# A change to a kernel

A Trainium2 kernel in Tile for eight cores. Each change is traced through the code before it is run; then its result is given, and at the end why.

## The inputs

From the reference program:

~~~python
D_MODEL = 2048
BATCH = 1
SEQ = 256
DEPTH = 1
GRID_W = 64
NA_HEAD_DIM = 64
NA_WIDTH = D_MODEL // 2
NA_HEADS = NA_WIDTH // NA_HEAD_DIM
NA_WIN_ROWS = 8
NA_WIN_COLS = 16
HG_KEY_DIM = 128
HG_VAL_DIM = 128
HG_WIDTH = D_MODEL // 2
HG_HEADS = HG_WIDTH // HG_VAL_DIM
HG_KEY_WIDTH = HG_HEADS * HG_KEY_DIM
HG_CHUNK = 64
N_BRANCHES = 2
NORM_EPS = 1e-6
IN_COLS = 4 * NA_WIDTH + 3 * HG_KEY_WIDTH + 2 * HG_WIDTH + N_BRANCHES * D_MODEL
kernel_name = "hybrid_natten_hgrn2_gated_merge_encoder"
_drawn_inputs = setup_float32
def setup_float32(seed: int = 0) -> dict:
    key = jax.random.key(0)
    ks = jax.random.split(key, 11)
    f32 = jnp.float32
    nrm = lambda k, s: jax.random.normal(k, s, f32)
    x = nrm(ks[0], (BATCH, SEQ, D_MODEL))
    norm_pre_w = 1.0 + 0.02 * nrm(ks[1], (DEPTH, D_MODEL))
    w_in = nrm(ks[2], (DEPTH, D_MODEL, IN_COLS)) * D_MODEL ** -0.5
    b_gate = 0.02 * nrm(ks[3], (DEPTH, N_BRANCHES * D_MODEL))
    na_rel_bias = 0.1 * nrm(ks[4], (DEPTH, NA_HEADS, 2 * NA_WIN_ROWS - 1, 2 * NA_WIN_COLS - 1))
    hg_lb_logits = 0.5 * nrm(ks[5], (DEPTH + 1, 2, HG_KEY_WIDTH))
    hg_norm_w = 1.0 + 0.02 * nrm(ks[6], (DEPTH, HG_WIDTH))
    w_branch = nrm(ks[7], (DEPTH, NA_WIDTH + HG_WIDTH, D_MODEL)) * NA_WIDTH ** -0.5
    w_out = nrm(ks[8], (DEPTH, D_MODEL, D_MODEL)) * D_MODEL ** -0.5
    norm_post_w = 1.0 + 0.02 * nrm(ks[9], (DEPTH, D_MODEL))
    return {"x": x, "norm_pre_w": norm_pre_w, "w_in": w_in, "b_gate": b_gate,
            "na_rel_bias": na_rel_bias, "hg_lb_logits": hg_lb_logits, "hg_norm_w": hg_norm_w,
            "w_branch": w_branch, "w_out": w_out, "norm_post_w": norm_post_w}
def setup_float32(seed=0):
    import zlib
    import numpy as np
    out = dict(_drawn_inputs(seed))
    spreads = {}
    factors = {'b_gate': 8.0, 'na_rel_bias': 12.269, 'hg_norm_w': 11.446, 'norm_post_w': 11.275}
    for name, (base, spread) in spreads.items():
        noise = np.random.default_rng([zlib.crc32(name.encode()), seed]).standard_normal(out[name].shape)
        drawn = base * np.exp(spread * noise) if base else spread * noise
        out[name] = __import__('jax').numpy.asarray(drawn.astype(out[name].dtype))
    for name, factor in factors.items():
        out[name] = (out[name] * factor).astype(out[name].dtype)
    return out
def setup_inputs():
    return {k: jnp.asarray(v).astype(jnp.bfloat16) for k, v in setup_float32(0).items()}
~~~

## The kernel

This version passes the check below.

~~~python
from contextlib import ExitStack
import concourse.bass as bass
import concourse.tile as tile
from concourse import mybir
BF = mybir.dt.bfloat16
F32 = mybir.dt.float32
I8 = mybir.dt.int8
ACT = mybir.ActivationFunctionType
ALU = mybir.AluOpType
AX = mybir.AxisListType
GROUP = [list(range(8))]
ALL8 = ("core_a", "core_b", "hbm")
T = 256
D = 2048
KC = 16
EPS = 1e-6
CLAMP = -40.0
def input_shard_spec():
    return {
        "na_rel_bias": (None, ALL8, None, None),
        "hg_lb_logits": (None, None, ALL8),
        "hg_norm_w": (None, ALL8),
        "w_branch": (None, None, ALL8),
        "w_out": (None, None, ALL8),
        "norm_post_w": (None, ALL8),
    }
def kernel(tc, ins, outs):
    nc = tc.nc
    V, S, G, PE, SP = nc.vector, nc.scalar, nc.gpsimd, nc.tensor, nc.sync
    x, w_in = ins["x"], ins["w_in"]
    out = outs[0]
    PSUM = bass.MemoryType.PSUM
    with tc.tile_pool(name="sb", bufs=1) as sb, tc.tile_pool(name="wk", bufs=2) as wk, tc.tile_pool(
        name="ps", bufs=2, space=PSUM
    ) as ps, tc.tile_pool(name="pg", bufs=2, space=PSUM) as pgp, ExitStack() as sched:
        ptx = ExitStack()
        ptp = ptx.enter_context(tc.tile_pool(name="pt", bufs=1, space=PSUM))
        pools, turns = [ps], [0]
        def bank(dt=F32):
            p = pools[turns[0] // 2 % len(pools)]
            turns[0] += 1
            return p.tile([128, 512 if dt == F32 else 1024], dt, name="bank", tag="bank")
        def gbank():
            return pgp.tile([128, 512], F32, name="gbank", tag="gbank")
        def lbank():
            return plp.tile([128, 512], F32, name="lbank", tag="lbank")
        sched.enter_context(tc.manual_schedule())
        epst = sb.tile([128, 1], F32, name="epst")
        G.memset(epst[:], EPS)
        one1 = sb.tile([128, 1], F32, name="one1")
        G.memset(one1[:], 1.0)
        def rsqrt(dst, src, scale):
            S.activation(out=dst, in_=src, func=ACT.Ln, scale=scale, bias=epst[:, 0:1])
            S.activation(out=dst, in_=dst, func=ACT.Exp, scale=-0.5)
        zz = sb.tile([128, 512], BF, name="zz")
        V.memset(zz[:], 0.0)
        xs = [[sb.tile([128, 1024], BF, name=f"xs{tt}{h}") for h in range(2)] for tt in range(2)]
        vec = sb.tile([KC, 128], BF, name="vec")
        vec2 = sb.tile([5, 128], BF, name="vec2")
        S.dma_start(out=vec[:], in_=ins["norm_pre_w"][0, :].rearrange("(k p) -> k p", p=128))
        for h in range(2):
            for tt in range(2):
                (SP, S)[h].dma_start(out=xs[tt][h][:], in_=x[0, tt * 128 : (tt + 1) * 128, h * 1024 : (h + 1) * 1024])
        S.preload_act_table_set("natural_log_exp_and_others")
        pid = SP.partition_id()
        vpid = V.partition_id()
        def split(name, n):
            return [sb.tile([128, KC // 2, n], BF, name=f"{name}{h}") for h in range(2)]
        def of(t):
            return lambda k: t[k // 8][:, k % 8, :]
        def load_cols(t, base, parts=(0, 1)):
            n = t[0].shape[2]
            for h in parts:
                SP.dma_start(
                    out=t[h][:],
                    in_=w_in[0, h * 1024 : (h + 1) * 1024, bass.ds(pid * n + base, n)].rearrange("(k p) c -> p k c", p=128),
                )
        def load_full(t, src, order=(0, 1)):
            for h in order:
                SP.dma_start(out=t[h][:], in_=src[0, h * 1024 : (h + 1) * 1024, :].rearrange("(k p) c -> p k c", p=128))
        def hold(*tiles):
            for t in tiles:
                G.memset(t[:, 0, 0:1], 0.0)
        def load_sec(w, base):
            for j in range(4):
                SP.dma_start(
                    out=w[j][:],
                    in_=w_in[0, bass.ds((pid % 2) * 1024, 1024), bass.ds((pid // 2) * 1024 + (base + j * 256), 256)].rearrange("(k p) c -> p k c", p=128),
                )
        (t_hz,) = (split(n, 128) for n in ("w_hz",))
        w_hg = [sb.tile([128, 8, 256], BF, name=f"w_hg{j}") for j in range(4)]
        w_na = [sb.tile([128, 8, 256], BF, name=f"w_na{j}") for j in range(4)]
        t_gb = w_hg[0:2]
        t_wb, t_wo = (split(n, 256) for n in ("wb", "wo"))
        t_ga = [sb.tile([128, n, 256], BF, name=f"w_ga{n}{i}") for i, n in enumerate((4, 4, 8))]
        w_hz, w_gb, wb, wo = (of(t) for t in (t_hz, t_gb, t_wb, t_wo))
        w_ga = lambda k: t_ga[k // 4][:, k % 4, :] if k < 8 else t_ga[2][:, k - 8, :]
        def load_ga(i, k0, n):
            SP.dma_start(out=t_ga[i][:], in_=w_in[0, k0 * 128 : (k0 + n) * 128, bass.ds(pid * 256 + 9216, 256)].rearrange("(k p) c -> p k c", p=128))
        load_ga(0, 0, 4)
        load_ga(1, 4, 4)
        SP.dma_start(out=vec2[0:4, :], in_=ins["hg_lb_logits"][:, :, :].rearrange("l d p -> (l d) p"))
        SP.dma_start(out=vec2[4:5, :], in_=ins["hg_norm_w"][:, :])
        load_sec(w_hg, 4096)
        load_sec(w_na, 0)
        ident = sb.tile([128, 128], BF, name="ident")
        G.memset(ident[:], 1.0)
        G.affine_select(out=ident[:], in_=ident[:], pattern=[[-1, 128]], compare_op=ALU.is_equal, fill=0.0, base=0, channel_multiplier=1)
        scs = sb.tile([128, 8], F32, name="scs")
        G.memset(scs[:], 1.0)
        G.memset(scs[:, 0:2], 0.125)
        scl = sb.tile([128, 1], F32, name="scl")
        V.tensor_copy(scl[:], scs[:, bass.ds(vpid, 1)])
        oEa = [sb.tile([128, 8, 128], BF, name=f"oEa{tt}") for tt in range(2)]
        oEb = [sb.tile([128, 8, 128], BF, name=f"oEb{tt}") for tt in range(2)]
        yE = [[sb.tile([128, 8, 128], BF, name=f"yE{tt}{c}") for c in range(2)] for tt in range(2)]
        zE = [[sb.tile([128, 8, 128], BF, name=f"zE{tt}{n}") for n in range(2)] for tt in range(2)]
        sE = [sb.tile([128, 8, 2], BF, name=f"sE{tt}") for tt in range(2)]
        ra = sb.tile([128, 8, T], BF, name="ra")
        rah = sb.tile([128, 8, T], BF, name="rah")
        bufs = oEa + oEb + yE[0] + yE[1] + zE[0] + zE[1] + sE + [ra, rah]
        cc = sched.enter_context(tc.collective(replica_groups=GROUP, shared_outs=[t[:] for t in bufs], sems=len(bufs)))
        used = []
        def gather(dst, src, **pat):
            sem = cc.sems[len(used)]
            used.append(sem)
            inc = cc.remote_dma_broadcast_einops(dst, src, remote_sem=sem, **(pat or {"repeat": "R p f -> S p R f"}))
            cc.wait_inc(sem, inc, acquire=[dst])
        ones = sb.tile([128, 128], BF, name="ones")
        G.memset(ones[:], 1.0)
        z16 = sb.tile([128, 2, 2, T], BF, name="z16")
        G.memset(z16[:], 0.0)
        lf1 = sb.tile([128, 2, 32], F32, name="lf1")
        lf2 = sb.tile([128, 2, 32], F32, name="lf2")
        G.memset(lf1[:], 0.0)
        G.memset(lf2[:], 0.0)
        qz = sb.tile([128, 2, T], BF, name="qz")
        G.memset(qz[:], 0.0)
        mf = sb.tile([128, 2, 2, 16], I8, name="mf")
        mb = sb.tile([128, 2, 2, 16], I8, name="mb")
        for m_, sgn in ((mf, 1), (mb, -1)):
            G.memset(m_[:], 1)
            for b in range(4):
                blk = m_[32 * b : 32 * b + 32, :, :, :]
                G.affine_select(out=blk, in_=blk, pattern=[[0, 2], [16 * sgn, 2], [sgn, 16]], compare_op=ALU.is_ge, fill=0.0, base=0, channel_multiplier=-sgn)
                if sgn == 1:
                    G.affine_select(out=blk, in_=blk, pattern=[[0, 2], [-16, 2], [0, 16]], compare_op=ALU.is_ge, fill=0.0, base=0, channel_multiplier=1)
                else:
                    G.affine_select(out=blk, in_=blk, pattern=[[0, 2], [16, 2], [0, 16]], compare_op=ALU.is_ge, fill=0.0, base=15, channel_multiplier=-1)
        flip = sb.tile([128, 128], BF, name="flip")
        G.memset(flip[:], 0.0)
        for p0 in (0, 64):
            G.memset(flip[p0 : p0 + 64, p0 : p0 + 64], 1.0)
            G.affine_select(out=flip[p0 : p0 + 64, p0 : p0 + 64], in_=flip[p0 : p0 + 64, p0 : p0 + 64], pattern=[[1, 64]], compare_op=ALU.is_equal, fill=0.0, base=-63, channel_multiplier=1)
        mk = sb.tile([128, 6, 64], BF, name="mk")
        G.memset(mk[:], 0.0)
        for p0 in (0, 64):
            lo, hi = mk[p0 : p0 + 64, :, 0:48], mk[p0 : p0 + 64, :, 16:64]
            G.affine_select(out=lo, in_=lo, pattern=[[0, 6], [1, 48]], compare_op=ALU.is_ge, fill=-1e30, base=-55, channel_multiplier=1)
            G.affine_select(out=hi, in_=hi, pattern=[[0, 6], [-1, 48]], compare_op=ALU.is_ge, fill=-1e30, base=54, channel_multiplier=-1)
        xT = sb.tile([128, KC, T], BF, name="xT")
        ss = sb.tile([128, 2, 4], F32, name="ss")
        rs = sb.tile([128, 2], F32, name="rs")
        vecf = sb.tile([128, KC], F32, name="vecf")
        npwf = vecf
        pwm = bank()
        for _ in range(5):
            PE.matmul(pwm[:], lhsT=zz[:, 0:128], rhs=zz[:], start=True, stop=True)
        V.memset(ss[:], 0.0)
        junk = [sb.tile([128, 1024], BF, name=f"junk{e}") for e in range(2)]
        def sq_s(tt, h, j, c0=0, c1=1024):
            S.activation(out=junk[0][:, c0:c1], in_=xs[tt][h][:, c0:c1], func=ACT.Square, accum_out=ss[:, tt, j : j + 1])
        def sq_v(tt, h, j, c0=0, c1=1024):
            V.scalar_tensor_tensor(out=junk[1][:, c0:c1], in0=xs[tt][h][:, c0:c1], scalar=1.0, in1=xs[tt][h][:, c0:c1], op0=ALU.mult, op1=ALU.mult, accum_out=ss[:, tt, j : j + 1])
        pnw = bank(BF)
        pts = [ptp.tile([128, 4, T], BF, name=f"pt{b}") for b in range(4)]
        def xpose(tt, b):
            for kk in range(4):
                k = b % 2 * 4 + kk
                PE.transpose(pts[b][:, kk, tt * 128 : tt * 128 + 128], xs[tt][b // 2][:, k * 128 : (k + 1) * 128], ident[:])
        def xevac_v(b):
            V.tensor_tensor(out=xT[:, b * 4 : b * 4 + 4, :], in0=pts[b][:], in1=vecf[:, b * 4 : b * 4 + 4].unsqueeze(2).to_broadcast([128, 4, T]), op=ALU.mult)
        def xevac_s(b):
            for kk in range(4):
                k = b * 4 + kk
                S.activation(out=xT[:, k, :], in_=pts[b][:, kk, :], func=ACT.Copy, scale=vecf[:, k : k + 1])
        xTh = sb.tile([128, 8, T], BF, name="xTh")
        def xhalf(b):
            V.tensor_copy(xTh[:, b * 4 : b * 4 + 4, :], xT[:, bass.ds((vpid % 2) * 8 + b * 4, 4), :])
        PE.transpose(pnw[:, 0:KC], vec[:], ident[0:KC, 0:KC])
        V.tensor_copy(vecf[:, 0:KC], pnw[:, 0:KC])
        xpose(0, 0)
        xpose(0, 1)
        for tt, b in ((1, 0), (1, 1), (0, 2), (0, 3), (1, 2), (1, 3)):
            xpose(tt, b)
        dl = sb.tile([128, 2, 2], F32, name="dl")
        sq_s(0, 0, 0)
        sq_v(1, 0, 0, 0, 512)
        sq_s(1, 0, 2, 512, 1024)
        xevac_v(0)
        xevac_s(1)
        xevac_v(2)
        xevac_s(3)
        xhalf(0)
        sq_s(1, 1, 1)
        sq_v(0, 1, 1, 0, 512)
        rrow = sb.tile([128, T], F32, name="rrow")
        def times_rrow(dst, src, n, E=V):
            E.tensor_tensor(out=dst, in0=src, in1=bass.AP(tensor=rrow[:].tensor, offset=rrow[:].offset, ap=[list(rrow[:].ap[0]), [0, n], [1, T]]), op=ALU.mult)
        def rrow_mm():
            pr = bank()
            for tt in range(2):
                for e in range(2):
                    PE.matmul(pr[:, tt * 128 : tt * 128 + 128], lhsT=ones[:], rhs=dg[:, tt, e, :], start=(e == 0), stop=(e == 1))
            S.copy(rrow[:], pr[:, 0:T])
        def projT(dst, w, k0=0, k1=KC):
            for k in range(k0, k1):
                PE.matmul(dst, lhsT=w(k), rhs=xT[:, k, :], start=(k == 0), stop=(k == KC - 1))
        def sec_mm(w, j, rhs, p, ks=None):
            for k, dd in [(k, dd) for k in ks for dd in range(2)] if ks else [(k, dd) for dd in range(2) for k in range(8)]:
                PE.matmul(p[dd], lhsT=w[j][:, k, dd * 128 : dd * 128 + 128], rhs=rhs[:, k, :], start=(k == 0), stop=(k == 7))
        def two(split=False):
            p = bank()
            return [p[:, 0:T], bank()[:, 0:T] if split else p[:, T : 2 * T]]
        ph = sb.tile([128, 8, T], BF, name="ph")
        xTn = sb.tile([128, 8, T], BF, name="xTn")
        gt = sb.tile([128, 2, 2, T], F32, name="gt")
        def gate_mm(pg, c, wg, h):
            for k in range(4 * h, 4 * h + 4):
                PE.matmul(pg[:, 0:T], lhsT=wg(k)[:, c * 128 : c * 128 + 128], rhs=xT[:, k, :], start=(k == 0), stop=(k == KC - 1))
        def gate_pre(b, c, pg):
            V.tensor_tensor(out=gt[:, b, c, :], in0=pg[:, 0:T], in1=rrow[:], op=ALU.mult)
        def gate_tanh(b, c):
            S.activation(out=gt[:, b, c, :], in_=gt[:, b, c, :], func=ACT.Tanh, scale=0.5, bias=bgf[:, 2 * b + c : 2 * b + c + 1])
        pga = [gbank(), gbank()]
        for q in range(2):
            for c in range(2):
                gate_mm(pga[c], c, w_ga, q)
        pnw2 = bank(BF)
        PE.transpose(pnw2[:, 0:5], vec2[:], ident[0:5, 0:5])
        vecg = sb.tile([128, 5], F32, name="vecg")
        V.tensor_copy(vecg[:], pnw2[:, 0:5])
        xhalf(1)
        sq_v(0, 1, 2, 512, 1024)
        V.tensor_reduce(out=rs[:], in_=ss[:], axis=AX.X, op=ALU.add)
        rsqrt(rs[:], rs[:], 1.0 / D)
        dg = sb.tile([128, 2, 2, 128], BF, name="dg")
        S.activation(out=dg[:, 0, 0, :], in_=ident[:], func=ACT.Copy, scale=rs[:, 0:1])
        V.tensor_scalar(out=dg[:, 1, 0, :], in0=ident[:], scalar1=rs[:, 1:2], scalar2=None, op0=ALU.mult)
        for tt in (1, 0):
            V.scalar_tensor_tensor(out=dg[:, tt, 1, :], in0=ident[:], scalar=rs[:, tt : tt + 1], in1=dg[:, tt, 0, :], op0=ALU.mult, op1=ALU.subtract)
        V.tensor_tensor(out=dl[:, 0, :], in0=vecg[:, 2:4], in1=vecg[:, 0:2], op=ALU.subtract)
        V.tensor_tensor(out=dl[:, 1, :], in0=vecg[:, 0:2], in1=vecg[:, 2:4], op=ALU.subtract)
        S.activation(out=dl[:], in_=dl[:], func=ACT.Exp)
        lb2 = sb.tile([128, 2, 2], F32, name="lb2")
        V.tensor_scalar(out=lb2[:], in0=dl[:], scalar1=1.0, scalar2=None, op0=ALU.add)
        V.reciprocal(out=lb2[:], in_=lb2[:])
        lnol = sb.tile([128, 2], F32, name="lnol")
        S.activation(out=lnol[:], in_=lb2[:, 1, :], func=ACT.Ln)
        p0 = two(True)
        sec_mm(w_hg, 0, xTh, p0, range(8))
        ptx.close()
        pools.append(sched.enter_context(tc.tile_pool(name="pm", bufs=2, space=PSUM)))
        turns[0] = 2
        plp = sched.enter_context(tc.tile_pool(name="pl", bufs=2, space=PSUM))
        rrow_mm()
        for j in range(4):
            p = two(j == 3) if j else p0
            if j:
                sec_mm(w_hg, j, xTh, p)
            for dd in range(2):
                times_rrow(ph[:, 2 * j + dd : 2 * j + dd + 1, :], p[dd].unsqueeze(1), 1)
            if j == 0:
                times_rrow(xTn[:, 0:4, :], xTh[:, 0:4, :], 4)
                times_rrow(xTn[:, 4:8, :], xTh[:, 4:8, :], 4, G)
        gather(rah[:], ph[:], rearrange="R p s f -> s p R f")
        hold(t_ga[2])
        load_ga(2, 8, 8)
        NBW = 5 * 31 + 64
        nbx = sb.tile([128, 2, NBW], BF, name="nbx")
        nb = sb.tile([128, 2, 6, 64], BF, name="nb")
        for r in range(2):
            SP.dma_start(
                out=nbx[r * 64 : r * 64 + 64, :, :],
                in_=bass.AP(tensor=ins["na_rel_bias"], offset=(5 - r) * 31 - 48, ap=[[1, 64], [465, 2], [1, NBW]]),
            )
        bg = sb.tile([4, 128], BF, name="bg")
        for b in range(2):
            SP.dma_start(out=bg[2 * b : 2 * b + 2, :], in_=ins["b_gate"][0, bass.ds(pid * 256 + 2048 * b, 256)].rearrange("(c p) -> c p", p=128))
        load_cols(t_hz, 8192)
        load_cols(t_gb, 9216 + 2048, (0,))
        qk = sb.tile([128, 3, T], F32, name="qk")
        ZW = 264
        Z = sb.tile([128, 2, ZW], F32, name="Z")
        V.memset(Z[:, :, 0:1], 0.0)
        zt = Z[:]
        fst = [None, None]
        rahs = rah[:].rearrange("p (s m) t -> p s m t", m=2)
        def forget_a(d):
            fl = wk.tile([128, T], F32, name="fl")
            fst[d] = fl
            V.tensor_tensor(out=fl[:], in0=rahs[:, 1 + d, 0, :], in1=rahs[:, 1 + d, 1, :], op=ALU.add)
            V.tensor_scalar(out=fl[:], in0=fl[:], scalar1=CLAMP, scalar2=None, op0=ALU.max)
        def forget_b():
            es = [[wk.tile([128, T], F32, name=f"e{i}") for i in range(3)] for d in range(2)]
            for d in range(2):
                S.activation(out=es[d][0][:], in_=fst[d][:], func=ACT.Exp, scale=-1.0)
            for d in range(2):
                e, l1, l2 = es[d]
                S.activation(out=l1[:], in_=e[:], func=ACT.Ln, bias=one1[:, 0:1])
                S.activation(out=l2[:], in_=e[:], func=ACT.Ln, scale=lb2[:, 0, d : d + 1], bias=one1[:, 0:1])
                V.tensor_tensor_scan(out=Z[:, d, 1 : 1 + T], data0=l2[:], data1=l1[:], initial=0.0, op0=ALU.add, op1=ALU.subtract)
                G.tensor_tensor(out=fst[d][:], in0=fst[d][:], in1=l1[:], op=ALU.add)
            for d in range(2):
                S.activation(out=qk[:, 2 * d, :], in_=fst[d][:], func=ACT.Exp, scale=-1.0, bias=lnol[:, d : d + 1])
        def zap(off, dims):
            return bass.AP(tensor=zt.tensor, offset=zt.offset + off, ap=[list(zt.ap[0])] + dims)
        def rel(dst, blk, ref):
            n = T // blk
            V.tensor_tensor(
                out=dst.rearrange("p d (n b) -> p d n b", b=blk),
                in0=zap(1, [[ZW - 1, 2], [blk, n], [1, blk]]),
                in1=zap(ref, [[ZW, 2], [blk, n], [0, blk]]),
                op=ALU.subtract)
        lvl, dvs = {}, {}
        def level_a(B):
            level_rel(B)
            level_exp(B)
        def level_rel(B):
            dv = sb.tile([128, 2, T], F32, name=f"dv{B}")
            dvs[B] = dv
            rel(dv[:], 2 * B, B)
        zn = sb.tile([128, 2, 1], F32, name="zn")
        def level_top():
            dv = sb.tile([128, 2, T], F32, name="dv128")
            dvs[128] = dv
            for d in range(2):
                y = 1 - d
                S.activation(out=dv[:, d, 0:128], in_=Z[:, d, y : y + 128], func=ACT.Exp, scale=-1.0, bias=Z[:, d, 128:129])
                S.activation(out=dv[:, d, 128:256], in_=Z[:, d, y + 128 : y + 256], func=ACT.Exp, bias=zn[:, d, :])
        def level_exp(B):
            dvv = dvs[B][:].rearrange("p d (n h b) -> p (d n) h b", h=2, b=B)
            S.activation(out=dvv[:, :, 0, :], in_=dvv[:, :, 0, :], func=ACT.Exp, scale=-1.0)
            S.activation(out=dvv[:, :, 1, :], in_=dvv[:, :, 1, :], func=ACT.Exp, scale=1.0)
        def level_b(B):
            dv5 = dvs[B][:].rearrange("p d (n h b) -> p d n h b", h=2, b=B)
            q5 = qk[:].rearrange("p d (n h b) -> p d n h b", h=2, b=B)
            if B > 16:
                L = sb.tile([128, 2, T], BF, name=f"L{B}")
                L5 = L[:].rearrange("p d (n h b) -> p d n h b", h=2, b=B)
                V.tensor_tensor(out=L5[:, :, :, 0, :], in0=dv5[:, :, :, 0, :], in1=q5[:, 0:2, :, 0, :], op=ALU.mult)
                G.tensor_tensor(out=L5[:, :, :, 1, :], in0=dv5[:, :, :, 1, :], in1=q5[:, 1:3, :, 1, :], op=ALU.mult)
                lvl[B] = L
            else:
                zv = z16[:].rearrange("p d w (n h b) -> p d w n h b", h=2, b=16)
                for d in range(2):
                    V.tensor_tensor(out=zv[:, d, d, :, 0, :], in0=dv5[:, d, :, 0, :], in1=q5[:, d, :, 0, :], op=ALU.mult)
                    G.tensor_tensor(out=zv[:, d, 1 - d, :, 1, :], in0=dv5[:, d, :, 1, :], in1=q5[:, d + 1, :, 1, :], op=ALU.mult)
        def level_mm(B):
            L = lvl[B]
            for n in range(T // (2 * B)):
                lo, mid, hi = n * 2 * B, n * 2 * B + B, (n + 1) * 2 * B
                for d in range(2):
                    s0, s1 = (lo, mid) if d == 0 else (mid, hi)
                    t0, t1 = (mid, hi) if d == 0 else (lo, mid)
                    PE.matmul(ppv[s0 % 128 : s0 % 128 + B, s0 // 128, t0:t1], lhsT=L[:, d, s0:s1], rhs=L[:, d, t0:t1], start=True, stop=True)
        pa = sb.tile([128, 8, T], BF, name="pa")
        def na_mm(j, engines):
            p = two(j == 3)
            sec_mm(w_na, j, xTn, p)
            for dd, e in enumerate(engines):
                if e == "s":
                    S.activation(out=pa[:, 2 * j + dd, :], in_=p[dd], func=ACT.Copy, scale=scl[:, 0:1])
                else:
                    V.tensor_scalar(out=pa[:, 2 * j + dd, :], in0=p[dd], scalar1=scl[:, 0:1], scalar2=None, op0=ALU.mult)
        def turn(dst, r4):
            for kt in range(2):
                for m in range(2):
                    PE.matmul(dst[:, kt * 128 : kt * 128 + 128], lhsT=r4[:, m, kt * 128 : kt * 128 + 128], rhs=ident[:], start=(m == 0), stop=(m == 1))
        na_mm(0, "ss")
        for d in range(2):
            forget_a(d)
        na_mm(1, "vv")
        forget_b()
        na_mm(2, "vs")
        for h in range(2):
            G.tensor_tensor(
                out=nb[:, h, :, :], in0=bass.AP(tensor=nbx[:].tensor, offset=nbx[:].offset + h * NBW, ap=[list(nbx[:].ap[0]), [31, 6], [1, 64]]),
                in1=mk[:], op=ALU.add)
        level_rel(64)
        V.tensor_scalar(out=zn[:], in0=Z[:, :, 128:129], scalar1=-1.0, scalar2=None, op0=ALU.mult)
        V.tensor_tensor(out=qk[:, 1, :], in0=rahs[:, 0, 0, :], in1=rahs[:, 0, 1, :], op=ALU.add)
        na_mm(3, "sv")
        level_top()
        level_rel(32)
        gather(ra[:], pa[:], rearrange="R p s f -> s p R f")
        hold(t_gb[1])
        load_cols(t_gb, 9216 + 2048, (1,))
        load_full(t_wb, ins["w_branch"])
        wpost = sb.tile([128, 256], BF, name="wpost")
        SP.dma_start(out=wpost[:], in_=bass.AP(tensor=ins["norm_post_w"], offset=0, ap=[[0, 128], [1, 256]]))
        load_full(t_wo, ins["w_out"])
        hv = sb.tile([128, 2, 128], BF, name="hv")
        pv = lbank()
        pp = lbank()
        ppv = pp[:].rearrange("p (a t) -> p a t", t=T)
        za = sb.tile([128, T], F32, name="za")
        zb = sb.tile([128, T], F32, name="zb")
        sga = sb.tile([128, T], F32, name="sga")
        sgb = sb.tile([128, T], F32, name="sgb")
        oTb = sb.tile([128, T], BF, name="oTb")
        ras = ra[:].rearrange("p (s m) t -> p s m t", m=2)
        kT = sb.tile([128, T], BF, name="kT")
        def qadd(h):
            hs = slice(h * 64, h * 64 + 64)
            V.tensor_tensor(out=qz[hs, h, :], in0=ras[hs, 0, 0, :], in1=ras[hs, 0, 1, :], op=ALU.add)
        def sigmoid_clamped(dst, z):
            S.activation(out=dst, in_=z, func=ACT.Exp, scale=-1.0)
            S.activation(out=dst, in_=dst, func=ACT.Ln, bias=one1[:, 0:1])
            S.activation(out=dst, in_=dst, func=ACT.Exp, scale=-1.0)
        pz = bank()
        projT(pz[:, 0:T], w_hz, 0, KC)
        bgf = sb.tile([128, 4], F32, name="bgf")
        pbg = bank(BF)
        PE.transpose(pbg[:, 0:4], bg[:], ident[0:4, 0:4])
        turn(pv, rahs[:, 3, :, :])
        gate_mm(pga[0], 0, w_ga, 2)
        level_b(128)
        level_exp(64)
        level_rel(16)
        level_exp(32)
        level_b(64)
        level_exp(16)
        S.copy(hv[:].rearrange("p k d -> p (k d)"), pv[:, 0:T])
        V.tensor_tensor(out=zb[:], in0=pz[:, 0:T], in1=rrow[:], op=ALU.mult)
        V.tensor_scalar(out=zb[:], in0=zb[:], scalar1=CLAMP, scalar2=None, op0=ALU.max)
        sigmoid_clamped(sgb[:], zb[:])
        qadd(0)
        V.tensor_tensor(out=kT[:], in0=ras[:, 1, 0, :], in1=ras[:, 1, 1, :], op=ALU.add)
        qadd(1)
        V.tensor_scalar(out=bgf[:], in0=pbg[:, 0:4], scalar1=0.5, scalar2=None, op0=ALU.mult)
        pw = bank()
        turn(pw, ras[:, 2, :, :])
        av = sb.tile([128, 2, 128], BF, name="av")
        S.copy(av[:], pw[:, 0:T].rearrange("p (k d) -> p k d", k=2))
        sps, mxs, pes, sms = [], [], [], []
        for qt in range(2):
            sp = bank()
            spv = sp[:].rearrange("p (h t) -> p h t", t=T)
            sps.append(spv)
            for h in range(2):
                PE.matmul(spv[:, h, :], lhsT=qz[:, h, qt * 128 : qt * 128 + 128], rhs=kT[:], start=True, stop=False)
                PE.matmul(spv[:, h, :], lhsT=flip[:], rhs=nb[:, h, 2 - 2 * qt : 6 - 2 * qt, :].rearrange("p j c -> p (j c)"), start=False, stop=True)
        dm = sb.tile([128, 2, T], F32, name="dm")
        rel(dm[:], 16, 8)
        V.tensor_scalar(out=dm[:], in0=dm[:], scalar1=-80.0, scalar2=80.0, op0=ALU.max, op1=ALU.min)
        ep = sb.tile([128, 2, T], F32, name="ep")
        en = sb.tile([128, 2, T], F32, name="en")
        S.activation(out=ep[:], in_=dm[:], func=ACT.Exp)
        S.activation(out=en[:], in_=dm[:], func=ACT.Exp, scale=-1.0)
        for qt in range(2):
            spv = sps[qt]
            mx = wk.tile([128, 2], F32, name="mx")
            V.tensor_reduce(out=mx[:], in_=spv, axis=AX.X, op=ALU.max, negate=True)
            mxs.append(mx)
            pe = wk.tile([128, 2, T], BF, name="pe")
            sm = wk.tile([128, 2], F32, name="sm")
            pes.append(pe)
            sms.append(sm)
            for h in range(2):
                S.activation(out=pe[:, h, :], in_=spv[:, h, :], func=ACT.Exp, bias=mx[:, h : h + 1], accum_out=sm[:, h : h + 1])
        G.tensor_tensor(out=za[:], in0=ras[:, 3, 0, :], in1=ras[:, 3, 1, :], op=ALU.add)
        G.tensor_scalar(out=za[:], in0=za[:], scalar1=CLAMP, scalar2=None, op0=ALU.max)
        level_b(32)
        level_b(16)
        lq = sb.tile([128, 2, T], BF, name="lq")
        lk = sb.tile([128, 2, T], BF, name="lk")
        V.tensor_tensor(out=lq[:, 0, :], in0=ep[:, 0, :], in1=qk[:, 1, :], op=ALU.mult)
        G.tensor_tensor(out=lk[:, 1, :], in0=ep[:, 1, :], in1=qk[:, 2, :], op=ALU.mult)
        V.tensor_tensor(out=lk[:, 0, :], in0=en[:, 0, :], in1=qk[:, 0, :], op=ALU.mult)
        G.tensor_tensor(out=lq[:, 1, :], in0=en[:, 1, :], in1=qk[:, 1, :], op=ALU.mult)
        G.tensor_tensor(out=zb[:], in0=zb[:], in1=sgb[:], op=ALU.mult)
        gate_mm(pga[0], 0, w_ga, 3)
        for B in (128, 64):
            level_mm(B)
        for h in (2, 3):
            gate_mm(pga[1], 1, w_ga, h)
        pgb = [bank()]
        gate_mm(pgb[0], 0, w_gb, 0)
        level_mm(32)
        pl = lbank()
        plv = pl[:, 0:128].rearrange("p (v a t) -> p v a t", v=2, a=2)
        for a in range(2):
            for b in range(4):
                c0 = a * 128 + b * 32
                o = slice(b * 32, b * 32 + 32)
                for d in range(2):
                    PE.matmul(ppv[o, a, c0 : c0 + 32], lhsT=z16[:, d, 0, c0 : c0 + 32], rhs=z16[:, d, 1, c0 : c0 + 32], start=(d == 0), stop=(d == 1))
        for a in range(2):
            for b in range(4):
                c0 = a * 128 + b * 32
                o = slice(b * 32, b * 32 + 32)
                for d in range(2):
                    PE.matmul(plv[o, d, a, :], lhsT=lk[:, d, c0 : c0 + 32], rhs=lq[:, d, c0 : c0 + 32], start=True, stop=True)
        gate_mm(pgb[0], 0, w_gb, 1)
        pT = sb.tile([128, 2, T], BF, name="pT")
        for a in range(2):
            S.copy(pT[:, a, :], ppv[:, a, :])
        S.activation(out=sga[:], in_=za[:], func=ACT.Exp, scale=-1.0)
        dqs = [wk.tile([128, 2, 128], BF, name="dq") for qt in range(2)]
        PTs = []
        def over_sum(qt):
            V.reciprocal(out=sms[qt][:], in_=sms[qt][:])
            for h in range(2):
                (V, G)[qt].tensor_scalar(out=dqs[qt][:, h, :], in0=ident[:], scalar1=sms[qt][:, h : h + 1], scalar2=None, op0=ALU.mult)
        pqs = []
        def softmaxT(qt):
            ptb = bank()
            pq_ = ptb[:].rearrange("p (h a t) -> p h a t", h=2, t=128)
            pqs.append(pq_)
            for h in range(2):
                for kt in range(2):
                    PE.matmul(pq_[:, h, kt, :], lhsT=pes[qt][:, h, kt * 128 : kt * 128 + 128], rhs=dqs[qt][:, h, :], start=True, stop=True)
            PTs.append(wk.tile([128, 2, 2, 128], BF, name="PT"))
        def diag(ap, b):
            return bass.AP(tensor=ap.tensor, offset=ap.offset + b * 32, ap=[list(ap.ap[0]), [T + 128, 2], [1, 32]])
        over_sum(0)
        over_sum(1)
        softmaxT(0)
        S.copy(PTs[0][:], pqs[0])
        S.activation(out=sga[:], in_=sga[:], func=ACT.Ln, bias=one1[:, 0:1])
        V.copy_predicated(lf1[:].rearrange("p a t -> p (a t)"), mf[:].rearrange("p a h t -> p (a h t)"), plv[:, 0, :, :].rearrange("p a t -> p (a t)"))
        V.copy_predicated(lf2[:].rearrange("p a t -> p (a t)"), mb[:].rearrange("p a h t -> p (a h t)"), plv[:, 1, :, :].rearrange("p a t -> p (a t)"))
        V.tensor_tensor(out=lf1[:], in0=lf1[:], in1=lf2[:], op=ALU.add)
        for b in range(4):
            o = slice(b * 32, b * 32 + 32)
            V.tensor_tensor(out=diag(pT[o, :, :], b), in0=diag(ppv[o, :, :], b), in1=lf1[o, :, :], op=ALU.add)
        for h in (2, 3):
            gate_mm(pgb[0], 0, w_gb, h)
        po = bank()
        for st in range(2):
            PE.matmul(po[:, 0:T], lhsT=hv[:, st, :], rhs=pT[:, st, :], start=(st == 0), stop=(st == 1))
        osq = sb.tile([128, T], BF, name="osq")
        S.activation(out=osq[:], in_=po[:, 0:T], func=ACT.Square)
        S.activation(out=sga[:], in_=sga[:], func=ACT.Exp, scale=-1.0)
        G.tensor_tensor(out=za[:], in0=za[:], in1=sga[:], op=ALU.mult)
        gate_pre(0, 0, pga[0])
        softmaxT(1)
        oTa = [sb.tile([128, 128], BF, name=f"oTa{tt}") for tt in range(2)]
        def na_mms(tt, poa):
            for h in range(2):
                hs = slice(h * 64, h * 64 + 64)
                for kt in range(2):
                    PE.matmul(poa[hs, :], lhsT=av[:, kt, hs], rhs=PTs[tt][:, h, kt, :], start=(kt == 0), stop=(kt == 1))
        def na_out(tt, poa):
            ts = slice(tt * 128, tt * 128 + 128)
            V.tensor_tensor(out=oTa[tt][:], in0=poa, in1=za[:, ts], op=ALU.mult)
            gather(oEa[tt][:], oTa[tt][:])
        def hg_out(tt):
            ts = slice(tt * 128, tt * 128 + 128)
            V.tensor_tensor(out=oTb[:, ts], in0=ob[:, ts], in1=rb[:, ts], op=ALU.mult)
            gather(oEb[tt][:], oTb[:, ts])
        pn = po[:, 256:512]
        na_mms(0, pl[:, 128:256])
        PE.matmul(pn, lhsT=ones[:], rhs=osq[:], start=True, stop=True)
        rb = sb.tile([128, T], F32, name="rb")
        rsqrt(rb[:], pn, 1.0 / 128)
        S.copy(PTs[1][:], pqs[1])
        S.preload_act_table_set("exp_and_others")
        pgb.append(gbank())
        for h in range(3):
            gate_mm(pgb[1], 1, w_gb, h)
        na_out(0, pl[:, 128:256])
        ob = sb.tile([128, T], F32, name="ob")
        V.scalar_tensor_tensor(out=ob[:], in0=po[:, 0:T], scalar=vecg[:, 4:5], in1=zb[:], op0=ALU.mult, op1=ALU.mult)
        hg_out(0)
        na_mms(1, pl[:, 384:512])
        gate_mm(pgb[1], 1, w_gb, 3)
        na_out(1, pl[:, 384:512])
        hg_out(1)
        gate_pre(0, 1, pga[1])
        G.tensor_scalar(out=wpost[:], in0=wpost[:], scalar1=0.5, scalar2=None, op0=ALU.mult)
        for c in range(2):
            gate_tanh(0, c)
        for c in range(2):
            gate_pre(1, c, pgb[c])
            gate_tanh(1, c)
        S.preload_act_table_set("natural_log_exp_and_others")
        yT = [[sb.tile([128, 128], BF, name=f"yT{tt}{c}") for c in range(2)] for tt in range(2)]
        py = {}
        def y_mm(tt, c, b):
            if (tt, c) not in py:
                py[tt, c] = bank()[:, 0:256].rearrange("p (b t) -> p b t", b=2)
            for r in range(8):
                PE.matmul(py[tt, c][:, b, :], lhsT=wb(b * 8 + r)[:, c * 128 : c * 128 + 128], rhs=(oEa, oEb)[b][tt][:, r, :], start=(r == 0), stop=(r == 7))
        def y_out(tt, c):
            ts = slice(tt * 128, tt * 128 + 128)
            yg = wk.tile([128, 2, 128], F32, name="yg")
            V.scalar_tensor_tensor(out=yg[:], in0=gt[:, :, c, ts], scalar=1.0, in1=py[tt, c], op0=ALU.add, op1=ALU.mult)
            V.tensor_tensor(out=yT[tt][c][:], in0=yg[:, 0, :], in1=yg[:, 1, :], op=ALU.add)
            gather(yE[tt][c][:], yT[tt][c][:])
        for tt in range(2):
            for c in range(2):
                y_mm(tt, c, 0)
            for c in range(2):
                y_mm(tt, c, 1)
                y_out(tt, c)
        px = [[gbank(), gbank()], [lbank(), lbank()]]
        def px_mm(tt):
            for i in range(2):
                n = 256 if tt and i else 512
                PE.matmul(px[tt][i][:, 0:n], lhsT=ident[:], rhs=xs[tt][1][:, i * 512 : i * 512 + n], start=True, stop=False)
            if tt:
                PE.matmul(pxb[:, 0:256], lhsT=ident[:], rhs=xs[tt][1][:, 768:1024], start=True, stop=False)
        px_mm(0)
        def rstd(tt):
            sst = wk.tile([128, 1], F32, name="sst")
            V.tensor_reduce(out=sst[:], in_=sE[tt][:, :, :], axis=AX.XY, op=ALU.add)
            rsqrt(sst[:], sst[:], 0.25 / D)
            return sst
        sst = [None, None]
        for tt in range(2):
            szb = wk.tile([128, 2], BF, name="szb")
            zm = [wk.tile([128, 128], BF, name=f"zm{n}") for n in range(2)]
            for n in range(2):
                pzz = bank()
                for c in range(2):
                    for r in range(8):
                        PE.matmul(pzz[:, 0:128], lhsT=yE[tt][c][:, r, :], rhs=wo(2 * r + c)[:, n * 128 : n * 128 + 128], start=(c == 0 and r == 0), stop=(c == 1 and r == 7))
                junk2 = wk.tile([128, 128], BF, name="junk2")
                if n == 0:
                    V.tensor_tensor(out=zm[n][:], in0=pzz[:, 0:128], in1=wpost[:, n * 128 : n * 128 + 128], op=ALU.mult)
                    gather(zE[tt][0][:], zm[0][:])
                with nc.allow_low_precision(reason="each of the 16 partial sums is rounded once"):
                    S.activation(out=junk2[:], in_=pzz[:, 0:128], func=ACT.Square, accum_out=szb[:, n : n + 1])
                if n == 1:
                    gather(sE[tt][:], szb[:])
                    V.tensor_tensor(out=zm[n][:], in0=pzz[:, 0:128], in1=wpost[:, n * 128 : n * 128 + 128], op=ALU.mult)
                    gather(zE[tt][1][:], zm[1][:])
        pxb = bank()
        px_mm(1)
        pw2 = bank()
        def warm(n):
            b = pw2
            for _ in range(n):
                PE.matmul(b[:], lhsT=zz[:, 0:128], rhs=zz[:], start=True, stop=True)
        warm(6)
        sst[0] = rstd(0)
        def put(tt, v, c0):
            SP.dma_start(out=out[0, tt * 128 : (tt + 1) * 128, c0 : c0 + 512], in_=v)
        for tt in range(2):
            f = sb.tile([128, 8, 256], BF, name=f"f{tt}")
            dz = wk.tile([128, 128], BF, name="dz")
            S.activation(out=dz[:], in_=ident[:], func=ACT.Copy, scale=sst[tt][:, 0:1])
            for n in range(2):
                cs = slice(n * 128, n * 128 + 128)
                V.tensor_scalar(out=f[:, 0:4, cs], in0=zE[tt][n][:, 0:4, :], scalar1=sst[tt][:, 0:1], scalar2=None, op0=ALU.mult)
            for p, r, nr in ((px[tt][0], 4, 2), (px[tt][1], 6, 1), (pxb, 7, 1)) if tt else ((px[tt][0], 4, 2), (px[tt][1], 6, 2)):
                pxv = p[:, 0 : nr * 256].rearrange("p (r n c) -> p r n c", r=nr, n=2)
                for n in range(2):
                    PE.matmul(pxv[:, :, n, :], lhsT=dz[:], rhs=zE[tt][n][:, r : r + nr, :], start=False, stop=(n == 1))
            def fv(i):
                return f[:, 2 * i : 2 * i + 2, :].rearrange("p r c -> p (r c)")
            def addx(E, i):
                E.tensor_tensor(out=fv(i), in0=fv(i), in1=xs[tt][0][:, i * 512 : i * 512 + 512], op=ALU.add)
            if tt == 0:
                addx(V, 0)
                put(tt, fv(0), 0)
                addx(G, 1)
                sst[1] = rstd(1)
                V.tensor_copy(fv(2), px[tt][0][:])
                put(tt, fv(2), 1024)
                put(tt, fv(1), 512)
                late = (fv(3), px[tt][1])
                warm(4)
            else:
                S.copy(late[0], late[1][:])
                put(0, late[0], 1536)
                for i in range(2):
                    addx(V, i)
                    put(tt, fv(i), 512 * i)
                S.copy(fv(2), px[tt][0][:])
                put(tt, fv(2), 1024)
                S.copy(f[:, 6, :], px[tt][1][:, 0:256])
                V.tensor_copy(f[:, 7, :], pxb[:, 0:256])
                put(tt, fv(3), 1536)
~~~

## The check

Each version is built for the chip and then run in the instruction-level simulator with its race detector on. The run must end, and the outputs must be finite and agree with the reference within bounds. A version can fail by a data race, a semaphore race, a deadlock, NaN or inf, wrong values, a read of memory that it has not written, or a refusal by the build. The simulator fills memory that was never written with NaN and refuses most reads of bytes that still belong to an earlier tile. Tile gives a tile its slot at its first write; tiles of one tag take their slots in the order in which the code first writes them, while other ready work may be reordered; a deadlock over slots is found when the kernel is built.

## Change 1, to the kernel above

~~~diff
--- before.py
+++ after.py
@@ -81,16 +81,16 @@
         def hold(*tiles):
             for t in tiles:
                 G.memset(t[:, 0, 0:1], 0.0)
-        def load_sec(w, base):
-            for j in range(4):
-                SP.dma_start(
-                    out=w[j][:],
-                    in_=w_in[0, bass.ds((pid % 2) * 1024, 1024), bass.ds((pid // 2) * 1024 + (base + j * 256), 256)].rearrange("(k p) c -> p k c", p=128),
-                )
+        def load_sec(dst, col, k0=0, n=8):
+            SP.dma_start(
+                out=dst[:],
+                in_=w_in[0, bass.ds((pid % 2) * 1024 + k0 * 128, n * 128), bass.ds((pid // 2) * 1024 + col, 256)].rearrange("(k p) c -> p k c", p=128),
+            )
         (t_hz,) = (split(n, 128) for n in ("w_hz",))
-        w_hg = [sb.tile([128, 8, 256], BF, name=f"w_hg{j}") for j in range(4)]
+        w_hg = [None] + [sb.tile([128, 8, 256], BF, name=f"w_hg{j}") for j in range(1, 4)]
+        w_h3 = [sb.tile([128, 4, 256], BF, name=f"w_h3{i}") for i in range(2)]
         w_na = [sb.tile([128, 8, 256], BF, name=f"w_na{j}") for j in range(4)]
-        t_gb = w_hg[0:2]
+        t_gb = w_hg[1:3]
         t_wb, t_wo = (split(n, 256) for n in ("wb", "wo"))
         t_ga = [sb.tile([128, n, 256], BF, name=f"w_ga{n}{i}") for i, n in enumerate((4, 4, 8))]
         w_hz, w_gb, wb, wo = (of(t) for t in (t_hz, t_gb, t_wb, t_wo))
@@ -101,8 +101,12 @@
         load_ga(1, 4, 4)
         SP.dma_start(out=vec2[0:4, :], in_=ins["hg_lb_logits"][:, :, :].rearrange("l d p -> (l d) p"))
         SP.dma_start(out=vec2[4:5, :], in_=ins["hg_norm_w"][:, :])
-        load_sec(w_hg, 4096)
-        load_sec(w_na, 0)
+        for i in range(2):
+            load_sec(w_h3[i], 4096, 4 * i, 4)
+        for j in range(1, 4):
+            load_sec(w_hg[j], 4096 + j * 256)
+        for j in range(3):
+            load_sec(w_na[j], j * 256)
         ident = sb.tile([128, 128], BF, name="ident")
         G.memset(ident[:], 1.0)
         G.affine_select(out=ident[:], in_=ident[:], pattern=[[-1, 128]], compare_op=ALU.is_equal, fill=0.0, base=0, channel_multiplier=1)
@@ -216,9 +220,10 @@
         def projT(dst, w, k0=0, k1=KC):
             for k in range(k0, k1):
                 PE.matmul(dst, lhsT=w(k), rhs=xT[:, k, :], start=(k == 0), stop=(k == KC - 1))
-        def sec_mm(w, j, rhs, p, ks=None):
-            for k, dd in [(k, dd) for k in ks for dd in range(2)] if ks else [(k, dd) for dd in range(2) for k in range(8)]:
-                PE.matmul(p[dd], lhsT=w[j][:, k, dd * 128 : dd * 128 + 128], rhs=rhs[:, k, :], start=(k == 0), stop=(k == 7))
+        def sec_mm(w, rhs, p, dds=(0, 1)):
+            for dd in dds:
+                for k in range(8):
+                    PE.matmul(p[dd], lhsT=w[:, k, dd * 128 : dd * 128 + 128], rhs=rhs[:, k, :], start=(k == 0), stop=(k == 7))
         def two(split=False):
             p = bank()
             return [p[:, 0:T], bank()[:, 0:T] if split else p[:, T : 2 * T]]
@@ -258,23 +263,31 @@
         lnol = sb.tile([128, 2], F32, name="lnol")
         S.activation(out=lnol[:], in_=lb2[:, 1, :], func=ACT.Ln)
         p0 = two(True)
-        sec_mm(w_hg, 0, xTh, p0, range(8))
+        for k in range(8):
+            for dd in range(2):
+                PE.matmul(p0[dd], lhsT=w_h3[k // 4][:, k % 4, dd * 128 : dd * 128 + 128], rhs=xTh[:, k, :], start=(k == 0), stop=(k == 7))
         ptx.close()
         pools.append(sched.enter_context(tc.tile_pool(name="pm", bufs=2, space=PSUM)))
         turns[0] = 2
         plp = sched.enter_context(tc.tile_pool(name="pl", bufs=2, space=PSUM))
-        rrow_mm()
-        for j in range(4):
-            p = two(j == 3) if j else p0
-            if j:
-                sec_mm(w_hg, j, xTh, p)
+        def evac_h(j, p):
             for dd in range(2):
                 times_rrow(ph[:, 2 * j + dd : 2 * j + dd + 1, :], p[dd].unsqueeze(1), 1)
-            if j == 0:
-                times_rrow(xTn[:, 0:4, :], xTh[:, 0:4, :], 4)
-                times_rrow(xTn[:, 4:8, :], xTh[:, 4:8, :], 4, G)
+        p1 = two()
+        sec_mm(w_hg[1], xTh, p1, (0,))
+        rrow_mm()
+        evac_h(0, p0)
+        sec_mm(w_hg[1], xTh, p1, (1,))
+        times_rrow(xTn[:, 0:4, :], xTh[:, 0:4, :], 4)
+        times_rrow(xTn[:, 4:8, :], xTh[:, 4:8, :], 4, G)
+        evac_h(1, p1)
+        for j in (2, 3):
+            p = two(True)
+            sec_mm(w_hg[j], xTh, p)
+            evac_h(j, p)
         gather(rah[:], ph[:], rearrange="R p s f -> s p R f")
-        hold(t_ga[2])
+        hold(w_na[3])
+        load_sec(w_na[3], 768)
         load_ga(2, 8, 8)
         NBW = 5 * 31 + 64
         nbx = sb.tile([128, 2, NBW], BF, name="nbx")
@@ -367,7 +380,7 @@
         pa = sb.tile([128, 8, T], BF, name="pa")
         def na_mm(j, engines):
             p = two(j == 3)
-            sec_mm(w_na, j, xTn, p)
+            sec_mm(w_na[j], xTn, p)
             for dd, e in enumerate(engines):
                 if e == "s":
                     S.activation(out=pa[:, 2 * j + dd, :], in_=p[dd], func=ACT.Copy, scale=scl[:, 0:1])
@@ -541,8 +554,8 @@
         for st in range(2):
             PE.matmul(po[:, 0:T], lhsT=hv[:, st, :], rhs=pT[:, st, :], start=(st == 0), stop=(st == 1))
         osq = sb.tile([128, T], BF, name="osq")
+        S.activation(out=sga[:], in_=sga[:], func=ACT.Exp, scale=-1.0)
         S.activation(out=osq[:], in_=po[:, 0:T], func=ACT.Square)
-        S.activation(out=sga[:], in_=sga[:], func=ACT.Exp, scale=-1.0)
         G.tensor_tensor(out=za[:], in0=za[:], in1=sga[:], op=ALU.mult)
         gate_pre(0, 0, pga[0])
         softmaxT(1)
~~~

### Trace

1. Hunks in order.
 - `load_sec` becomes one DMA with `dst, col, k0, n`. `w_hg[0]` is replaced by two tiles `w_h3[0..1]` of [128,4,256], and `t_gb` moves from `w_hg[0:2]` to `w_hg[1:3]`.
 - The loads become two halves for `w_h3`, `w_hg[1..3]` and `w_na[0..2]`.
 - `sec_mm` takes a tile and a `dds` list.
 - The section loop is unrolled: `p1` is taken before `rrow_mm()`, its halves straddle it, and j=2 now uses `two(True)`. This shifts the turn counter of tag `bank`.
 - `hold(t_ga[2])` becomes `hold(w_na[3])` plus a late `load_sec(w_na[3], 768)`.
 - `na_mm` passes `w_na[j]`.
 - On ScalarE, the `sga` Exp and the `osq` Square swap places.

2. Load indices. For `w_h3[i]` the rows are `(pid % 2) * 1024 + k0 * 128` with k0 = 0 or 4, length 512. The last row end is 1024+512+512 = 2048, which is in bounds. The columns start at `(pid // 2) * 1024 + 4096`, as old j=0 did.
 - `w_hg[j]` uses 4096+256j, and `w_na` uses 0, 256, 512 and later 768; all equal the old `base + j * 256`.
 - Destination [128,4,256] matches 512 rows as (k p) with k=4.
 - The matmul reads `w_h3[k // 4][:, k % 4, ...]`: k=0 gives tile 0 row 0, k=5 gives tile 1 row 1 (global k=5), and k=7 gives tile 1 row 3. This is correct.
 - Space: 4 KiB per partition becomes 2+2 KiB, so there is no growth. Names `w_h30`, `w_h31` collide with none printed.

3. Is anything still using `w_hg[0]`, now None? `t_gb = w_hg[1:3]`, the loops `range(1, 4)`, `sec_mm(w_hg[1], ...)` and `for j in (2, 3)` all avoid it. `of(t_gb)` gives k//8 = 0 for `w_hg[1]` and 1 for `w_hg[2]`; both have last dimension 256, so `load_cols` gets n=256. No use remains.

4. Does a gate load overwrite section weights still being read? `load_cols(t_gb, ..., (0,))` writes `w_hg[1]`; its readers are the two `sec_mm(w_hg[1], ...)` calls, both earlier in the code. Half 1 writes `w_hg[2]` after `hold(t_gb[1])`; its readers `sec_mm(w_hg[2], xTh, p)` are earlier too. These are write-after-read pairs on tracked tiles, and Tile places the waits. `w_gb` is first read at `gate_mm(pgb[0], 0, w_gb, 0)`, after both loads in the code.

5. PSUM turns. Before the pool change, `ps` hands out pwm, pnw, pnw2, p0a, p0b on slots 0,1,0,1,0. The counter is then set to 2 with two pools.
 - p1 is turn 2 (pm0) and pr is turn 3 (pm1). j=2 takes turns 4,5 (ps1, ps0) and j=3 takes 6,7 (both in `pm`).
 - First writes follow that order: `sec_mm(w_hg[1], xTh, p1, (0,))` precedes `rrow_mm()`.
 - j=2 needs p0 released: `evac_h(0, p0)` is earlier. j=3 needs p1 and pr released: `evac_h(1, p1)` and `S.copy(rrow[:], pr[:, 0:T])` are earlier.
 - The pools `pm` and `pl` take the four banks of `pts`; their readers `xevac_v` and `xevac_s` stand before `ptx.close()`.

6. The counter now leaves the section at 8, where the old code left 7, so every later assignment moves. Could a bank be wanted before its last reader in code order?
 - na0 is 8 (ps1), na1 9 (ps0), na2 10 (`pm`), and na3 11,12 (`pm`, ps1). na3's second bank follows na0, already evacuated in `na_mm(0, "ss")`.
 - pz is 13 (ps0), after na1's evacuation. pbg is 14 (`pm`), after na2. pw is 15 (`pm`), after na3's first half.
 - The score banks are 16 (ps1) and 17 (ps0). The latter follows pz, whose reader `V.tensor_tensor(out=zb[:], in0=pz[:, 0:T], ...)` is earlier.
 - pgb[0] is 18 (`pm`), following pbg, read by the `bgf` scaling earlier. softmaxT(0) is 19 (`pm`), after `S.copy(av[:], pw...)`.
 - po is 20 (ps1) and softmaxT(1) is 21 (ps0); the score exponentials are earlier.
 - py(0,0) is 22 and py(0,1) is 23 (both in `pm`), after `S.copy(PTs[0][:], pqs[0])` and `gate_pre(1, c, pgb[c])`.
 - py(1,0) is 24 (ps1), after `ob` and `rb` read po. py(1,1) is 25 (ps0), after `S.copy(PTs[1][:], pqs[1])`.
 - pzz takes 26 to 29, each after the matching `y_out`. pxb is 30 and pw2 is 31, after the tt=0 pzz readers.
 Every slot edge points backward in the code, so no cycle forms among the queues.

7. Does splitting `p1` around `rrow_mm()` damage its first half? `p1 = two()` puts both halves in one bank. The first group runs k=0..7 to its stop. The second group's start then clears the has_written bits over the bank, but the Trainium skill's PSUM page says only bits are cleared, not data. Nothing accumulates into half 0 afterwards, so its values stay. `evac_h(1, p1)` stands after both groups, and VectorE reads p0's banks meanwhile, not p1's.

8. p0 interleaves dd=0 and dd=1 over k, so two groups are open at once. In one bank the second start would clear the first's bits, per that page. `p0 = two(True)` gives separate banks, so each group owns its bits. Closed.

9. `rrow` and `xTn`. `rrow_mm()` precedes `evac_h(0, p0)`, the first reader of `rrow`; `dg` and `ones` are written earlier. `times_rrow(xTn...)` writes rows 0:4 on VectorE and 4:8 on GPSIMD, and GPSIMD's operands `xTh` and `rrow` are in SBUF. `ph` gets rows 0..7 from j=0,1,2,3 before `gather(rah[:], ph[:], ...)`. The number of gathers, and thus `cc.sems`, is unchanged.

10. `w_na[3]` is first written by `hold`, a GPSIMD memset of [128,1] in SBUF, then fully overwritten by the SP DMA. The pair is a tracked write-after-write, so the zero cannot land last. Its reader, `na_mm(3, "sv")`, is later in the code and waits on the DMA. `load_ga(2, 8, 8)` loses its hold, but nothing wrote or read `t_ga[2]` before it, and its first reader is `gate_mm(pga[0], 0, w_ga, 2)`.
 Could the SP queue block on the memset for ever? The memset follows the gather of `rah` in program order, as the old hold did; it needs nothing from the SP loads behind it.

11. `sec_mm` calls: `w[:, k, ...]` now gets a tile in both callers, `w_hg[j]` and `w_na[j]`. No call keeps the old `j` or `ks` argument. Default `dds` covers both halves.

12. The ScalarE swap: Exp on `sga` needs its Ln, issued earlier on ScalarE. Square needs `po`, and `PE.matmul(pn, lhsT=ones[:], rhs=osq[:], ...)` still follows the Square. `za` is multiplied by `sga` on GPSIMD after both. The operands are independent, so results do not change.

13. Weighing. No certain fault was found on any schedule, and no possible one remains open. The riskiest new access is the early `p1` and the one-step turn shift, closed by `evac_h(1, p1)` before j=3 and by the slot table of step 6. Next is the late `w_na[3]` load, closed by tracked writes before `na_mm(3, "sv")`. The forecast is that the version passes.

Verdict before the run: it passes the check (chance of passing: 91 in 100).

### Result

The version passed the check.

## Why change 1 passed

A near version deadlocked:

~~~text
concourse.bass_interp.DeadlockException: Deadlock detected!
Tile bank_389 (needed by I-390, InstMatmult from kernel.py::218) is waiting for a slot of tag 'bank' (without tag= or offset=, a tile's tag is its name) of pool 'ps' (bufs=2); all of that tag's slots are held by bank_354, bank_355.
If the tiles on a line above must be live at the same time, raise bufs= for their tag or give some of them another tag.
Core 0, ins I-391, InstMatmult from kernel.py::218 deadlocked waiting for instruction I-390, InstMatmult from kernel.py::218 to start in instruction I-391
[cut]
~~~

From that version to this one:

~~~diff
--- before.py
+++ after.py
@@ -274,5 +274,5 @@
             for dd in range(2):
                 times_rrow(ph[:, 2 * j + dd : 2 * j + dd + 1, :], p[dd].unsqueeze(1), 1)
-        p1 = two(True)
+        p1 = two()
         sec_mm(w_hg[1], xTh, p1, (0,))
         rrow_mm()
~~~

The tightest place is the PSUM bank that `rrow_mm()` takes while p0 is still live. `bank` chooses its pool with `turns[0] // 2 % len(pools)`. After `turns[0] = 2`, turns 2 and 3 come from `pm`, and 4 and 5 from `ps`. Both `ps` slots are held by the two banks of `p0 = two(True)`. They come free only after `evac_h(0, p0)`, which multiplies by `rrow`, and `rrow` is written from pr by `S.copy(rrow[:], pr[:, 0:T])`.

Here `p1 = two()` takes one bank, turn 2, so pr is turn 3 and gets the second `pm` slot. The row is written, p0 is evacuated, and j=2 can take turns 4 and 5 in `ps`.

The near version's `p1 = two(True)` took turns 2 and 3, which pushed pr to turn 4, in `ps`. Its message has bank_389 waiting in pool 'ps' with both slots held by bank_354 and bank_355. The line it names, 218, is the matmul in `rrow_mm()` (the diff of change 1 puts `def projT` at line 220, two lines below), so bank_389 is pr; by the turn count the two holders are the halves of p0. pr waited for p0's release, and that release waited for pr.

One bank is safe for p1 because its two groups run one after the other. By the Trainium skill's PSUM page, the second start clears written bits, not data. The slot rule comes from the code and the message.

On a chip. No chip run of this version is shown, and a pass in the simulator leaves that open.

The trace in hindsight. The forecast was right. Step 5 decided it: it places pr at turn 3 in `pm`. It did not say that p0 cannot be released before pr has a bank, and step 13 credits `evac_h(1, p1)` before j=3 instead, so the ring the near version met was avoided in its table but not named. Recounted, the counter does end at 8 (old code 7), and the turns 8 to 31 of step 6 fall in the pools it gives. The pass settles the slot doubts of steps 5 and 6 and, in the simulator, the late `w_na[3]` load of step 10.

To carry over. When a change adds or widens a bank before a tile whose result is needed to release older banks of that tag, recount the turn counter and check that the tile's pool is not the one those older banks fill.
